# Cross-engine waits of the scalar engine in the state-space and stick-breaking phase of the fused two-block kernel

A Trainium2 kernel in raw Bass, reviewed for correctness before it was run.

## The reference

~~~python
import math
import jax, jax.numpy as jnp
from jax import lax
import numpy as np
D_MODEL = 1024
BATCH = 1
SEQ = 256
DEPTH = 1
CHUNK = 64
D_SSM = D_MODEL // 2
SSM_GROUP = 16
N_GROUPS = D_SSM // SSM_GROUP
STATE = 64
N_HEADS = 8
HEAD_DIM = 64
D_ATTN = N_HEADS * HEAD_DIM
D_IN = D_SSM + 3 * D_ATTN
D_FF = 4 * D_MODEL
Q_BLOCK = 128
EPS = 1e-6
DT_MIN = 1e-3
DT_MAX = 1e-1
def rmsnorm(x, g):
    xf = x.astype(jnp.float32)
    y = xf * lax.rsqrt(jnp.mean(xf * xf, axis=-1, keepdims=True) + EPS)
    return (y * g.astype(jnp.float32)).astype(x.dtype)
def s5_branch(u, A_re, A_im, log_dt, B_re, B_im, C_re, C_im, D_skip, w_glu, b_glu):
    f32 = jnp.float32
    bsz, seq, _ = u.shape
    uf = u.astype(f32)
    ug = uf.reshape(bsz, seq, N_GROUPS, SSM_GROUP)
    lam = lax.complex(A_re.astype(f32), A_im.astype(f32))
    dt = jnp.exp(log_dt.astype(f32))[:, None]
    a_bar = jnp.exp(lam * dt)
    b_bar = ((a_bar - 1.0) / lam)[..., None] * lax.complex(B_re.astype(f32), B_im.astype(f32))
    bu = lax.complex(jnp.einsum('bsgc,gpc->bsgp', ug, b_bar.real),
                     jnp.einsum('bsgc,gpc->bsgp', ug, b_bar.imag))
    a = jnp.broadcast_to(a_bar, (1, seq, N_GROUPS, STATE))
    def combine(left, right):
        a_l, b_l = left
        a_r, b_r = right
        return a_r * a_l, a_r * b_l + b_r
    _, states = lax.associative_scan(combine, (a, bu), axis=1)
    y = (jnp.einsum('bsgp,gcp->bsgc', states.real, C_re.astype(f32))
         - jnp.einsum('bsgp,gcp->bsgc', states.imag, C_im.astype(f32)))
    y = y.reshape(bsz, seq, D_SSM) + D_skip.astype(f32) * uf
    y = jax.nn.gelu(y)
    y = y * jax.nn.sigmoid(y @ w_glu.astype(f32) + b_glu.astype(f32))
    return y.astype(u.dtype)
def stick_breaking_attention(q, k, v):
    f32 = jnp.float32
    bsz, seq, nh, dh = q.shape
    nb = seq // Q_BLOCK
    qb = q.astype(f32).reshape(bsz, nb, Q_BLOCK, nh, dh).transpose(1, 0, 2, 3, 4)
    kf = k.astype(f32)
    vf = v.astype(f32)
    key_pos = jnp.arange(seq)
    scale = HEAD_DIM ** -0.5
    def one_block(args):
        blk, q_blk = args
        q_pos = blk * Q_BLOCK + jnp.arange(Q_BLOCK)
        z = jnp.einsum('bqhd,bkhd->bhqk', q_blk, kf) * scale
        mask = key_pos[None, :] < q_pos[:, None]
        log_fail = jnp.where(mask, jax.nn.log_sigmoid(-z), 0.0)
        after = lax.cumsum(log_fail, axis=3, reverse=True) - log_fail
        log_w = jax.nn.log_sigmoid(z) + after
        w = jnp.where(mask, jnp.exp(log_w), 0.0)
        return jnp.einsum('bhqk,bkhd->bqhd', w, vf)
    out = lax.map(one_block, (jnp.arange(nb), qb))
    return out.transpose(1, 0, 2, 3, 4).reshape(bsz, seq, nh * dh).astype(q.dtype)
def first_inputs(seed: int = 0) -> dict:
    key = jax.random.key(seed)
    ks = jax.random.split(key, 22)
    f32 = jnp.float32
    def nrm(k, shape, scale):
        return jax.random.normal(k, shape, f32) * scale
    x = nrm(ks[0], (BATCH, SEQ, D_MODEL), 1.0)
    norm_mix = 1.0 + nrm(ks[1], (DEPTH, D_MODEL), 0.02)
    w_in = nrm(ks[2], (DEPTH, D_MODEL, D_IN), D_MODEL ** -0.5)
    A_re = -0.5 + nrm(ks[3], (DEPTH, N_GROUPS, STATE), 0.01)
    A_im = jnp.pi * jnp.arange(STATE, dtype=f32) + nrm(ks[4], (DEPTH, N_GROUPS, STATE), 0.01)
    log_dt = jax.random.uniform(ks[5], (DEPTH, N_GROUPS), f32, math.log(DT_MIN), math.log(DT_MAX))
    B_re = nrm(ks[6], (DEPTH, N_GROUPS, STATE, SSM_GROUP), (2 * SSM_GROUP) ** -0.5)
    B_im = nrm(ks[7], (DEPTH, N_GROUPS, STATE, SSM_GROUP), (2 * SSM_GROUP) ** -0.5)
    C_re = nrm(ks[8], (DEPTH, N_GROUPS, SSM_GROUP, STATE), STATE ** -0.5)
    C_im = nrm(ks[9], (DEPTH, N_GROUPS, SSM_GROUP, STATE), STATE ** -0.5)
    D_skip = nrm(ks[10], (DEPTH, D_SSM), 1.0)
    w_glu = nrm(ks[11], (DEPTH, D_SSM, D_SSM), D_SSM ** -0.5)
    b_glu = nrm(ks[12], (DEPTH, D_SSM), 0.02)
    w_up_ssm = nrm(ks[13], (DEPTH, D_SSM, D_MODEL), D_SSM ** -0.5)
    w_up_attn = nrm(ks[14], (DEPTH, D_ATTN, D_MODEL), D_ATTN ** -0.5)
    w_gate = nrm(ks[15], (DEPTH, D_MODEL, 2 * D_MODEL), D_MODEL ** -0.5)
    b_gate = nrm(ks[16], (DEPTH, 2 * D_MODEL), 0.02)
    w_out = nrm(ks[17], (DEPTH, D_MODEL, D_MODEL), D_MODEL ** -0.5)
    norm_mlp = 1.0 + nrm(ks[18], (DEPTH, D_MODEL), 0.02)
    w_ff1 = nrm(ks[19], (DEPTH, D_MODEL, D_FF), D_MODEL ** -0.5)
    w_ff2 = nrm(ks[20], (DEPTH, D_FF, D_MODEL), D_FF ** -0.5)
    norm_final = 1.0 + nrm(ks[21], (D_MODEL,), 0.02)
    return {"x": x, "norm_mix": norm_mix, "w_in": w_in, "A_re": A_re, "A_im": A_im,
            "log_dt": log_dt, "B_re": B_re, "B_im": B_im, "C_re": C_re, "C_im": C_im,
            "D_skip": D_skip, "w_glu": w_glu, "b_glu": b_glu, "w_up_ssm": w_up_ssm,
            "w_up_attn": w_up_attn, "w_gate": w_gate, "b_gate": b_gate, "w_out": w_out,
            "norm_mlp": norm_mlp, "w_ff1": w_ff1, "w_ff2": w_ff2, "norm_final": norm_final}
def first_block(x, norm_mix, w_in, A_re, A_im, log_dt, B_re, B_im, C_re, C_im, D_skip, w_glu, b_glu,
              w_up_ssm, w_up_attn, w_gate, b_gate, w_out, norm_mlp, w_ff1, w_ff2, norm_final):
    h = x
    bsz, seq, _ = x.shape
    for l in range(DEPTH):
        u = rmsnorm(h, norm_mix[l])
        proj = u @ w_in[l]
        u_ssm, q, k, v = jnp.split(proj, [D_SSM, D_SSM + D_ATTN, D_SSM + 2 * D_ATTN], axis=-1)
        y_ssm = s5_branch(u_ssm, A_re[l], A_im[l], log_dt[l], B_re[l], B_im[l], C_re[l], C_im[l],
                          D_skip[l], w_glu[l], b_glu[l])
        y_attn = stick_breaking_attention(q.reshape(bsz, seq, N_HEADS, HEAD_DIM),
                                          k.reshape(bsz, seq, N_HEADS, HEAD_DIM),
                                          v.reshape(bsz, seq, N_HEADS, HEAD_DIM))
        gates = jax.nn.sigmoid((u @ w_gate[l] + b_gate[l]).astype(jnp.float32)).astype(u.dtype)
        g_ssm, g_attn = jnp.split(gates, 2, axis=-1)
        merged = g_ssm * (y_ssm @ w_up_ssm[l]) + g_attn * (y_attn @ w_up_attn[l])
        h = h + merged @ w_out[l]
        hid = jax.nn.relu(rmsnorm(h, norm_mlp[l]) @ w_ff1[l])
        h = h + (hid * hid) @ w_ff2[l]
    return rmsnorm(h, norm_final)
DEPTH_2 = 2
CONF_WIDTH = 512
CONF_KERNEL = 31
SC_WIDTH = 512
SC_KERNEL = 3
MLA_HEADS = 8
QK_NOPE = 64
QK_ROPE = 32
V_HEAD = 64
Q_LORA = 384
KV_LORA = 256
MLA_WIDTH = MLA_HEADS * V_HEAD
ROPE_THETA = 10000.0
N_BRANCH = 3
LN_EPS = 1e-5
RMS_EPS = 1e-6
DEEPNORM_ALPHA = (2 * DEPTH_2) ** 0.25
DEEPNORM_BETA = (8 * DEPTH_2) ** -0.25
ADA_SCALE = 0.5
IN_SIZES = (2 * CONF_WIDTH, CONF_WIDTH, 3 * SC_WIDTH, SC_WIDTH, Q_LORA, KV_LORA, QK_ROPE, MLA_WIDTH, N_BRANCH * D_MODEL)
D_IN_2 = 2 * CONF_WIDTH + CONF_WIDTH + 3 * SC_WIDTH + SC_WIDTH + Q_LORA + KV_LORA + QK_ROPE + MLA_WIDTH + N_BRANCH * D_MODEL
def layer_norm(x, g, b):
    x32 = x.astype(jnp.float32)
    mu = jnp.mean(x32, axis=-1, keepdims=True)
    var = jnp.mean(jnp.square(x32 - mu), axis=-1, keepdims=True)
    y = (x32 - mu) * lax.rsqrt(var + LN_EPS)
    return (y * g.astype(jnp.float32) + b.astype(jnp.float32)).astype(x.dtype)
def rms_norm(x, g):
    x32 = x.astype(jnp.float32)
    y = x32 * lax.rsqrt(jnp.mean(jnp.square(x32), axis=-1, keepdims=True) + RMS_EPS)
    return (y * g.astype(jnp.float32)).astype(x.dtype)
def causal_depthwise_conv(x, w):
    k_width, ch = w.shape
    return lax.conv_general_dilated(
        x, w.astype(x.dtype)[:, None, :], window_strides=(1,), padding=((k_width - 1, 0),),
        dimension_numbers=("NWC", "WIO", "NWC"), feature_group_count=ch)
def rope_tables(positions):
    inv_freq = ROPE_THETA ** (-jnp.arange(0, QK_ROPE, 2, dtype=jnp.float32) / QK_ROPE)
    ang = positions.astype(jnp.float32)[..., None] * inv_freq
    return jnp.cos(ang), jnp.sin(ang)
def apply_rope(x, cos, sin):
    cos = cos.astype(x.dtype)
    sin = sin.astype(x.dtype)
    x1, x2 = jnp.split(x, 2, axis=-1)
    return jnp.concatenate([x1 * cos - x2 * sin, x2 * cos + x1 * sin], axis=-1)
def causal_block_attention(q, k, v):
    b, s, h, dv = v.shape
    scale = (QK_NOPE + QK_ROPE) ** -0.5
    key_idx = jnp.arange(s)
    def one_block(i):
        start = i * Q_BLOCK
        qb = lax.dynamic_slice_in_dim(q, start, Q_BLOCK, axis=1)
        sc = jnp.einsum("bqhd,bkhd->bhqk", qb, k, preferred_element_type=jnp.float32) * scale
        q_idx = start + jnp.arange(Q_BLOCK)
        mask = key_idx[None, :] <= q_idx[:, None]
        sc = jnp.where(mask[None, None], sc, -jnp.inf)
        p = jax.nn.softmax(sc, axis=-1).astype(v.dtype)
        return jnp.einsum("bhqk,bkhd->bqhd", p, v)
    out = lax.map(one_block, jnp.arange(s // Q_BLOCK))
    return out.transpose(1, 0, 2, 3, 4).reshape(b, s, h, dv)
def hybrid_layer(x, c_act, cos, sin, w_ada, b_ada, w_in, conv_a_w, conv_a_b, ln_a_g, ln_a_b, w_a_out,
                 conv_b_w, w_b_out, q_norm_g, kv_norm_g, w_uq, w_ukv, w_c_out, w_o, ln_g, ln_b):
    b, s, _ = x.shape
    ada = c_act @ w_ada + b_ada
    shift, scale, gate = jnp.split(ada, 3, axis=-1)
    u = x * (1.0 + scale[:, None, :]) + shift[:, None, :]
    proj = jnp.einsum("bsd,dp->bsp", u, w_in)
    split_pts = [int(v) for v in np.cumsum(IN_SIZES)[:-1]]
    a_in, a_gate, b_in, b_gate, q_lat, kv_lat, k_rope, c_gate, merge_logits = jnp.split(proj, split_pts, axis=-1)
    a1, a2 = jnp.split(a_in, 2, axis=-1)
    a = a1 * jax.nn.sigmoid(a2)
    a = causal_depthwise_conv(a, conv_a_w) + conv_a_b
    a = jax.nn.silu(layer_norm(a, ln_a_g, ln_a_b))
    y_a = jnp.einsum("bsc,cd->bsd", a * jax.nn.silu(a_gate), w_a_out)
    xb, gb, gc = jnp.split(b_in, 3, axis=-1)
    yb = gb * causal_depthwise_conv(gc * xb, conv_b_w)
    y_b = jnp.einsum("bsc,cd->bsd", yb * jax.nn.silu(b_gate), w_b_out)
    q = jnp.einsum("bsr,rk->bsk", rms_norm(q_lat, q_norm_g), w_uq).reshape(b, s, MLA_HEADS, QK_NOPE + QK_ROPE)
    q_nope, q_pe = jnp.split(q, [QK_NOPE], axis=-1)
    q_pe = apply_rope(q_pe, cos[:, :, None, :], sin[:, :, None, :])
    kv = jnp.einsum("bsr,rk->bsk", rms_norm(kv_lat, kv_norm_g), w_ukv).reshape(b, s, MLA_HEADS, QK_NOPE + V_HEAD)
    k_nope, v = jnp.split(kv, [QK_NOPE], axis=-1)
    k_pe = apply_rope(k_rope, cos, sin)[:, :, None, :]
    qf = jnp.concatenate([q_nope, q_pe], axis=-1)
    kf = jnp.concatenate([k_nope, jnp.broadcast_to(k_pe, (b, s, MLA_HEADS, QK_ROPE))], axis=-1)
    o = causal_block_attention(qf, kf, v).reshape(b, s, MLA_WIDTH)
    y_c = jnp.einsum("bsc,cd->bsd", o * jax.nn.silu(c_gate), w_c_out)
    g_a, g_b, g_c = jnp.split(jax.nn.sigmoid(merge_logits), N_BRANCH, axis=-1)
    m = g_a * y_a + g_b * y_b + g_c * y_c
    out = jnp.einsum("bsd,de->bse", m, w_o)
    return layer_norm(DEEPNORM_ALPHA * x + gate[:, None, :] * out, ln_g, ln_b)
def second_inputs(seed: int = 0) -> dict:
    key = jax.random.key(seed)
    ks = jax.random.split(key, 24)
    L, D = DEPTH_2, D_MODEL
    def nrm(k, shape, scale):
        return jax.random.normal(k, shape, dtype=jnp.float32) * scale
    x = nrm(ks[0], (BATCH, SEQ, D), 1.0)
    c = nrm(ks[1], (BATCH, D), 1.0)
    offsets = jax.random.randint(ks[2], (BATCH, 1), 0, 1024, dtype=jnp.int32)
    positions = (jnp.arange(SEQ, dtype=jnp.int32)[None, :] + offsets).astype(jnp.int32)
    return {
        "x": x,
        "c": c,
        "positions": positions,
        "w_ada": nrm(ks[3], (L, D, 3 * D), ADA_SCALE * D ** -0.5),
        "b_ada": nrm(ks[4], (L, 3 * D), 0.02),
        "w_in": nrm(ks[5], (L, D, D_IN_2), D ** -0.5),
        "conv_a_w": nrm(ks[6], (L, CONF_KERNEL, CONF_WIDTH), CONF_KERNEL ** -0.5),
        "conv_a_b": nrm(ks[7], (L, CONF_WIDTH), 0.02),
        "ln_a_g": 1.0 + nrm(ks[8], (L, CONF_WIDTH), 0.02),
        "ln_a_b": nrm(ks[9], (L, CONF_WIDTH), 0.02),
        "w_a_out": nrm(ks[10], (L, CONF_WIDTH, D), DEEPNORM_BETA * CONF_WIDTH ** -0.5),
        "conv_b_w": nrm(ks[11], (L, SC_KERNEL, SC_WIDTH), SC_KERNEL ** -0.5),
        "w_b_out": nrm(ks[12], (L, SC_WIDTH, D), DEEPNORM_BETA * SC_WIDTH ** -0.5),
        "q_norm_g": 1.0 + nrm(ks[13], (L, Q_LORA), 0.02),
        "kv_norm_g": 1.0 + nrm(ks[14], (L, KV_LORA), 0.02),
        "w_uq": nrm(ks[15], (L, Q_LORA, MLA_HEADS * (QK_NOPE + QK_ROPE)), Q_LORA ** -0.5),
        "w_ukv": nrm(ks[16], (L, KV_LORA, MLA_HEADS * (QK_NOPE + V_HEAD)), KV_LORA ** -0.5),
        "w_c_out": nrm(ks[17], (L, MLA_WIDTH, D), DEEPNORM_BETA * MLA_WIDTH ** -0.5),
        "w_o": nrm(ks[18], (L, D, D), DEEPNORM_BETA * D ** -0.5),
        "ln_g": 1.0 + nrm(ks[19], (L, D), 0.02),
        "ln_b": nrm(ks[20], (L, D), 0.02),
    }
def second_block(x, c, positions, w_ada, b_ada, w_in, conv_a_w, conv_a_b, ln_a_g, ln_a_b, w_a_out,
              conv_b_w, w_b_out, q_norm_g, kv_norm_g, w_uq, w_ukv, w_c_out, w_o, ln_g, ln_b):
    c_act = jax.nn.silu(c)
    cos, sin = rope_tables(positions)
    h = x
    for l in range(DEPTH_2):
        h = hybrid_layer(h, c_act, cos, sin, w_ada[l], b_ada[l], w_in[l], conv_a_w[l], conv_a_b[l],
                         ln_a_g[l], ln_a_b[l], w_a_out[l], conv_b_w[l], w_b_out[l], q_norm_g[l],
                         kv_norm_g[l], w_uq[l], w_ukv[l], w_c_out[l], w_o[l], ln_g[l], ln_b[l])
    return h
def setup_inputs(seed=0):
    out = dict(first_inputs(seed))
    for name, value in second_inputs(seed + 1).items():
        if name != "x":
            out[name + "_2"] = value
    return out
def reference(
    x, norm_mix, w_in, A_re, A_im, log_dt, B_re, B_im, C_re, C_im, D_skip, w_glu, b_glu,
    w_up_ssm, w_up_attn, w_gate, b_gate, w_out, norm_mlp, w_ff1, w_ff2, norm_final, c_2,
    positions_2, w_ada_2, b_ada_2, w_in_2, conv_a_w_2, conv_a_b_2, ln_a_g_2, ln_a_b_2,
    w_a_out_2, conv_b_w_2, w_b_out_2, q_norm_g_2, kv_norm_g_2, w_uq_2, w_ukv_2, w_c_out_2,
    w_o_2, ln_g_2, ln_b_2,
):
    x = first_block(
        x, norm_mix, w_in, A_re, A_im, log_dt, B_re, B_im, C_re, C_im, D_skip, w_glu, b_glu,
        w_up_ssm, w_up_attn, w_gate, b_gate, w_out, norm_mlp, w_ff1, w_ff2, norm_final,
    )
    return second_block(
        x, c_2, positions_2, w_ada_2, b_ada_2, w_in_2, conv_a_w_2, conv_a_b_2, ln_a_g_2,
        ln_a_b_2, w_a_out_2, conv_b_w_2, w_b_out_2, q_norm_g_2, kv_norm_g_2, w_uq_2, w_ukv_2,
        w_c_out_2, w_o_2, ln_g_2, ln_b_2,
    )
_drawn_inputs = setup_inputs
def setup_inputs(seed=0):
    import zlib
    import numpy as np
    out = dict(_drawn_inputs(seed))
    spreads = {}
    factors = {'norm_mix': 5.242,
     'A_re': 200.0,
     'A_im': 3.214,
     'log_dt': 3.423,
     'B_re': 4.565,
     'B_im': 4.572,
     'C_re': 4.59,
     'C_im': 4.588,
     'b_glu': 8.0,
     'b_gate': 8.0,
     'norm_mlp': 3.313,
     'norm_final': 2.754,
     'b_ada_2': 8.0,
     'conv_a_w_2': 3.494,
     'conv_a_b_2': 8.0,
     'ln_a_g_2': 8.0,
     'ln_a_b_2': 8.0,
     'w_a_out_2': 3.21,
     'q_norm_g_2': 8.0,
     'kv_norm_g_2': 8.0,
     'w_uq_2': 8.0,
     'w_ukv_2': 4.176,
     'w_c_out_2': 4.274}
    for name, (base, spread) in spreads.items():
        noise = np.random.default_rng([zlib.crc32(name.encode()), seed]).standard_normal(out[name].shape)
        drawn = base * np.exp(spread * noise) if base else spread * noise
        out[name] = __import__('jax').numpy.asarray(drawn.astype(out[name].dtype))
    for name, factor in factors.items():
        out[name] = (out[name] * factor).astype(out[name].dtype)
    return out
~~~

## The kernel before

This version passed the check below.

Parts that the change does not touch are left out, as marked.

~~~python
import math
from contextlib import ExitStack
import numpy as np
import concourse.bass as bass
from concourse import mybir
F32 = mybir.dt.float32
F32R = mybir.dt.float32r
I32 = mybir.dt.int32
ALU = mybir.AluOpType
ACT = mybir.ActivationFunctionType
AX = mybir.AxisListType
P = 128
T = 256
D = 1024
KT = D // P
W = 512
WT = W // P
HEADS = 8
DH = 64
DFF = 4 * D
GROUPS, CIN, STATE = 32, 16, 64
PAIRS = GROUPS // 2
CONV_A, CONV_B = 31, 3
CONV_PARTS = 8
CONV_STEP = -(-CONV_A // CONV_PARTS)
NOPE, ROPE = 64, 32
QK = NOPE + ROPE
QL, KVL = 384, 256
LAYERS = 2
RMS_EPS, LN_EPS = 1e-6, 1e-5
ALPHA = (2 * LAYERS) ** 0.25
SCALE2 = QK ** -0.5
BIG = 3.0e38
A1, A2, AG = 0, W, 2 * W
XB, GB, GC, BG = 3 * W, 4 * W, 5 * W, 6 * W
CQ = 7 * W
CKV = CQ + QL
CKR = CKV + KVL
CG = CKR + ROPE
CM = CG + W
COL = {}
# ... lines 42 to 51 left out
NPAR = _at
ADA = LAYERS * 3 * D // 256
FOUR = 4
FINE, COARSE = 32, T // 32
ADA_PARTS = ((0, 14), (14, 17), (17, 20), (20, 24))
RAW = 4
HL = 3
SLOT = 2048
LN2_HI, LN2_LO = 0.693359375, -2.12194440e-4
TWO_PI = (6.28125, 1.9350051879882812e-3, 3.0199159819e-7)
PI_IN = 3.1415925
ROUND = 12582912.0
def schedule():
# ... lines 65 to 125 left out
    for m in range(HEADS + 1):
# ... lines 127 to 129 left out
        if m < HEADS:
            step("stick_soft", m)
            step("state", 2 * m)
            step("stick_fails", m)
        step("ada_turn", m)
        if m + 1 < HEADS:
            step("stick_scores", m + 1)
        if m < HEADS:
            step("bu", 2 * m + 1)
            panel("gate", 0, m, "w_gate", 0, 256 * m, KT, 256, 1)
        if 2 * m + 2 < PAIRS:
            step("bu", 2 * m + 2)
        if m:
# ... lines 143 to 145 left out
        if m < HEADS:
            step("state", 2 * m + 1)
        if m in (2, 4):
            step("table", f + 1)
# ... lines 150 to 155 left out
        if m < HEADS:
            ada_panel(m + 1)
            step("ada_take", m + 1)
    step("split", "ctx")
    ada_panel(9)
    step("ada_take", 9)
# ... lines 162 to 302 left out
PANELS, ORDER = schedule()
SPLIT = [q for q in PANELS if q["split"]]
# ... lines 305 to 308 left out
ROOTS = [("norm", 0), ("norm", 1), ("norm", 2)]
for _l in range(LAYERS):
    ROOTS += [("lat_q", _l), ("lat_kv", _l), ("var_a", _l), ("var", _l)]
SUMS = [("norm", 0), ("norm", 1), ("norm", 2)]
for _l in range(LAYERS):
    SUMS += [("lat", _l), ("mean_a", _l), ("var_a", _l), ("mean", _l), ("var", _l)]
def build(nc, t, out, marks, dry):
    ctx = ExitStack()
    with ctx:
        sems = {}
        counts = {}
        def sem(name):
            if name not in sems:
                sems[name] = ctx.enter_context(nc.semaphore(name))
# ... lines 323 to 355 left out
        def sb(name, shape, dt=F32):
            return ctx.enter_context(nc.sbuf_tensor(name, shape, dt))
        def bank(name):
            return ctx.enter_context(nc.psum_tensor(name, [P, 512], F32))
# ... lines 360 to 394 left out
        AREA = 18110
# ... lines 396 to 423 left out
        coarse = cut(2, 16, COARSE)
        decay = cut(PAIRS)
        ramp = cut(FINE)
        spare = cut(80)
# ... lines 428 to 436 left out
        cross = rows5[:, 2 * T:4 * T].rearrange("p (a b c) -> p a b c", a=2, b=COARSE)
        wave = [[waves[:, WT * (2 * n + i):WT * (2 * n + i) + WT, :] for i in range(2)] for n in range(2)]
        ct_neg = [root[:, 0, :].rearrange("p (a b) -> p a b", a=2), rows5[:, 4 * T:5 * T].rearrange("p (a b) -> p a b", a=2)]
        yv = tmp[:, 0:4, :]
# ... lines 441 to 480 left out
        OPERANDS = {
            "u0": u_operand(tmp, "rows", None),
            "ctx": v_operand(context1, 0, WT, None, None),
            "y": v_operand(yv, 1, WT, "rows", None),
            "yg": v_operand(yv, 0, WT, "rows", groups_of("up_attn")[-1]),
            "u1": u_operand(merged, "rows", groups_of("gate")[-1]),
            "u2": u_operand(tmp, "rows", groups_of("out")[-1]),
        }
        for l in range(LAYERS):
            OPERANDS["u", l] = u_operand(tmp, "rows", groups_of("ff1")[-1] if l == 0 else groups_of("w_o", 0)[-1])
            OPERANDS["ql", l] = v_operand(q_lat, 1, 3, "rows",
                                          groups_of("ff2")[-1] if l == 0 else groups_of("branch0", 0)[-1])
            OPERANDS["kvl", l] = v_operand(kv_lat, 0, 2, "rows",
                                           groups_of("ff2")[-1] if l == 0 else groups_of("branch2", 0)[-1])
            OPERANDS["b", l] = v_operand(bconv, 1, WT, "bg", groups_of("uq", l)[-1])
            OPERANDS["a", l] = v_operand(acc, 1, WT, "rows", groups_of("branch1", l)[-1])
            OPERANDS["c", l] = v_operand(cgate, 0, WT, "rows", groups_of("ukv", l)[-1])
            OPERANDS["m", l] = u_operand(mer, "merge0", groups_of("merge0", l)[-1])
        FUSED = ("u0", "u2", ("u", 0), ("u", 1))
        USES = {"ssm": "u0", "q": "u0", "k": "u0", "v": "u0", "gate": "u0", "up_attn": "ctx", "glu": "y",
                "up_ssm": "yg", "out": "u1", "ff1": "u2"}
        def operand_of(q):
            if q["job"] in USES:
                return USES[q["job"]]
            own = {"uq": "ql", "ukv": "kvl", "branch1": "b", "branch0": "a", "branch2": "c", "w_o": "m"}
            return own.get(q["job"], "u"), q["layer"]
        def sums_before(key):
            if key == ("norm", 1):
                return sem("state"), over("state", PAIRS - 1)
            key = SUMS[SUMS.index(key) - 1]
            name = "nmean" if key[0] in ("mean_a", "mean") else "root"
            return sem(name), over(name, ("lat_kv", key[1]) if key[0] == "lat" else key)
        def next_splits(at, ahead):
            passed = sum(q["split"] for q in PANELS[:at])
            within = RAW if PANELS[at]["split"] else 2
            while ahead[0] < min(passed + HL, len(SPLIT)) and SPLIT[ahead[0]]["index"] < at + within:
                yield SPLIT[ahead[0]]
                ahead[0] += 1
        def first_splits(n, ahead):
            while ahead[0] < n:
                yield SPLIT[ahead[0]]
                ahead[0] += 1
        block = ctx.enter_context(nc.Block())
        @block.sync
        def _(sp):
            for j in range(4):
                sp.dma_start(h[:, 2 * j:2 * j + 2, :], t["x_t"].rearrange("(k p) n -> p k n", p=P)[:, 2 * j:2 * j + 2, :]
                             ).then_inc(sem(f"x_landed{j}"), 16)
            for q in PANELS:
                n = q["index"] % RAW
                if q["index"] >= RAW:
                    past = PANELS[q["index"] - RAW]
                    if past["split"]:
                        sp.wait_ge(*slot_free(past))
                    else:
                        sp.wait_ge(sem("groups"), past["g"] + 1)
                w = t[q["name"]][q["layer"], q["row"]:q["row"] + P * q["kt"], q["col"]:q["col"] + q["cols"]]
                sp.dma_start(slot(raw, q), w.rearrange("(k p) n -> p k n", p=P)).then_inc(sem(f"raw{n}"), 16)
            for j in range(4):
                sp.wait_ge(sem("affine"), over("affine", LAYERS - 1, 2 * j + 1))
                sp.dma_start(out.rearrange("(k p) n -> p k n", p=P)[:, 2 * j:2 * j + 2, :],
                             h[:, 2 * j:2 * j + 2, :]).then_inc(sem("stored"), 16)
            sp.wait_ge(sem("stored"), 4 * 16)
        @block.gpsimd
        def _(pool):
            c = Count("const")
            pool.dma_start(par[:, :], t["params"]).then_inc(sem("par_landed"), 16)
            pool.dma_start(bst, t["b_state"]).then_inc(sem("s5_landed"), 16)
            pool.dma_start(ct, t["c_state"]).then_inc(sem("s5_landed"), 16)
            pool.dma_start(pos[NOPE:QK, :], t["positions"].partition_broadcast(ROPE)).then_inc(sem("pos_landed"), 16)
            pool.memset(ones[:, :], 1.0).then_inc(*c.event("const", "ones"))
            pool.memset(nones[:, :], -1.0).then_inc(*c.step())
            pool.memset(ident[:, :], 0.0).then_inc(*c.step())
            pool.memset(mask1[:, :], 1.0).then_inc(*c.step())
            pool.memset(neg1[:, :], 0.0).then_inc(*c.step())
            pool.memset(mask2[:, :], 0.0).then_inc(*c.step())
            pool.memset(ntri[:, :], -1.0).then_inc(*c.step())
            pool.memset(rot[:, :], 0.0).then_inc(*c.step())
            pool.wait_ge(*c.last)
            pool.affine_select(out=ident[:, :], in_=ident[:, :], compare_op=ALU.not_equal, fill=1.0,
                                      base=0, pattern=[[-1, P]], channel_multiplier=1).then_inc(*c.step())
            pool.affine_select(out=ntri[:, :], in_=ntri[:, :], compare_op=ALU.is_ge, fill=0.0,
                                      base=0, pattern=[[-1, P]], channel_multiplier=1).then_inc(*c.step())
            for lo, w in ((0, 256), (256, 128)):
                pool.affine_select(out=mask1[:, lo:lo + w], in_=mask1[:, lo:lo + w], compare_op=ALU.is_gt,
                                          fill=0.0, base=0, pattern=[[1, w]], channel_multiplier=-1).then_inc(*c.step())
                pool.affine_select(out=neg1[:, lo:lo + w], in_=neg1[:, lo:lo + w], compare_op=ALU.is_gt,
                                          fill=-BIG, base=0, pattern=[[1, w]], channel_multiplier=-1).then_inc(*c.step())
            for lo in (0, 256):
                pool.affine_select(out=mask2[:, lo:lo + P], in_=mask2[:, lo:lo + P], compare_op=ALU.is_ge,
                                          fill=-BIG, base=0, pattern=[[-1, P]], channel_multiplier=1).then_inc(*c.step())
            half_rope = ROPE // 2
            for sign, base in ((-1.0, -half_rope), (1.0, half_rope)):
                pool.wait_ge(*c.last)
                pool.affine_select(out=rot[NOPE:QK, :], in_=rot[NOPE:QK, :], compare_op=ALU.not_equal,
                                          fill=sign, base=base, pattern=[[-1, ROPE]], channel_multiplier=1).then_inc(*c.step())
            pool.wait_ge(*c.last)
            pool.memset(sums[:, :, :], 0.0).then_inc(*c.event("const", "all"))
            k = Count("wave_step")
            def table(f, _):
                if f == 0:
                    pool.wait_ge(sem("base"), over("base"))
                if f >= 2:
                    pool.wait_ge(sem("state"), over("state", FOUR * (f - 2) + FOUR - 1))
                for half in range(2):
                    pairs = slice(FOUR * f + 2 * half, FOUR * f + 2 * half + 2)
                    wide = [P, 2, COARSE, FINE]
                    fc, fs = (fine[:, i, pairs, :].unsqueeze(2).broadcast_to(wide) for i in range(2))
                    cc, cs = (coarse[:, i, pairs, :].unsqueeze(3).broadcast_to(wide) for i in range(2))
                    wc, ws = (w[:, 2 * half:2 * half + 2, :].rearrange("p a (b c) -> p a b c", b=COARSE) for w in wave[f % 2])
                    for w, a, b, op in ((wc, (fc, cc), (fs, cs), ALU.subtract), (ws, (fs, cc), (fc, cs), ALU.add)):
                        pool.wait_ge(*k.last)
                        pool.tensor_tensor(w, *a, ALU.mult).then_inc(*k.step())
                        pool.wait_ge(*k.last)
                        pool.tensor_tensor(cross, *b, ALU.mult).then_inc(*k.step())
                        pool.wait_ge(*k.last)
                        pool.tensor_tensor(w, w, cross, op).then_inc(*(k.event("wave", f) if half and w is ws else k.step()))
            for kind, a, _ in ORDER:
                if kind == "table":
                    table(a, _)
        @block.scalar
        def _(act):
            c = Count("act")
            ahead = [0]
            def fn(out_, in_, func, **kw):
                act.wait_ge(*c.last)
                return act.activation(out_, in_, func, **kw)
            def split_ahead(n, _):
                high_halves(first_splits(n, ahead))
            def silu(_, __):
                act.wait_ge(sem("par_landed"), 16)
                act.wait_ge(sem("const"), over("const", "all"))
                fn(silu_c[:, :], col("c", 0, KT), ACT.Sigmoid).then_inc(*c.event("c_sig"))
            def high_halves(some):
                for q in some:
                    act.wait_ge(*landed(q))
                    if q["s"] >= HL:
                        past = SPLIT[q["s"] - HL]
                        act.wait_ge(sem("groups"), past["g"] + past["groups"] - 1 + 1)
                        act.wait_ge(*slot_free(past))
                    n = q["kt"] * q["cols"]
                    act.activation(w_hi[:, q["s"] % HL, 0:n], raw[:, q["index"] % RAW, 0:n], ACT.Copy).then_inc(*c.event("w_hi", q["s"]))
            def take(g, dst, src, func=ACT.Copy, **kw):
                act.wait_ge(sem("groups"), g + 1)
                act.wait_ge(*c.last)
                act.activation(dst, src, func, **kw).then_inc(*c.bank_free(g))
            def square_root(key, region, mean_of, eps, which=0):
                act.wait_ge(sem("stats"), over("stats", ("lat", key[1]) if key[0] in ("lat_q", "lat_kv") else key))
                if key[0] != "norm" or key[1]:
                    act.wait_ge(sem("rstd"), over("rstd", ROOTS[ROOTS.index(key) - 1]))
                fn(root[:, which, :], p_s[:, region * T:region * T + T], ACT.Sqrt, bias=eps,
                   scale=1.0 / mean_of).then_inc(*c.event("root", key))
            def split(key, _):
                o = OPERANDS[key]
                if o["after"] is not None:
                    act.wait_ge(sem("groups"), o["after"] + 1)
                if isinstance(key, tuple) and key[0] == "u":
                    l = key[1]
                    act.wait_ge(sem("scale1"), over("scale1", l))
                    for j in range(KT):
                        if l == 0:
                            act.wait_ge(sem("h_rows"), over("h_rows", j))
                        else:
                            act.wait_ge(sem("ln_rows"), over("ln_rows", l - 1, j // 2))
                        fn(u_hi[:, j, :], h[:, j, :], ACT.Identity, bias=shift1[:, j:j + 1],
                           scale=scale1[:, j:j + 1]).then_inc(*(c.event("hi", key, j // 2) if j % 2 else c.step()))
                    return
                if key == "ctx":
                    act.wait_ge(sem("state"), over("state", PAIRS - FOUR - 1))
                for j, (a, b) in enumerate(o["pieces"]):
                    if o["ready"] == "rows":
                        act.wait_ge(sem("rows"), over("rows", key, j))
                    elif o["ready"]:
                        act.wait_ge(sem("gt_used"), over("gt_used", find(o["ready"], key[1], j if len(o["pieces"]) > 1 else 1)["gt"]))
                    fn(o["hi"][:, a:b, :], o["src"][:, a:b, :], ACT.Copy).then_inc(*c.event("hi", key, j))
            def norm_squares(k, j):
                if k == 0:
                    act.wait_ge(sem(f"x_landed{j}"), 16)
                else:
                    for s, v in emptied([groups_of("out" if k == 1 else "ff2")[j - 4]]):
                        act.wait_ge(s, v)
                fn(tmp[:, 2 * j:2 * j + 2, :], h[:, 2 * j:2 * j + 2, :], ACT.Square).then_inc(*c.event("squares", ("norm", k), j))
            def norm(k, _):
                square_root(("norm", k), 0, D, RMS_EPS)
            def ada_take(i, _):
                if i:
                    act.wait_ge(sem("ada_turned"), over("ada_turned", i - 1))
                g = find("ada", i // 12, i % 12)["g"]
                take(g, root[:, 1, :], pg[g % 2][:, 0:256])
            def panel(p, _):
                q = PANELS[p]
                job, l, n, g = q["job"], q["layer"], q["n"], q["g"]
                high_halves(next_splits(p, ahead))
                both = pair(pg[g % 2][:, :])
                if job == "ssm":
                    take(g, ussm[:, 2 * n:2 * n + 2, :], both)
                elif job == "q":
                    take(g, q1[:, 2 * n:2 * n + 2, :], both, scale=DH ** -0.5)
                elif job == "k":
                    take(g, k1[:, 2 * n:2 * n + 2, :], both)
                elif job == "v":
                    take(g, v1[:, :, 256 * n:256 * n + 256], both)
                elif job == "gate":
                    act.wait_ge(sem("groups"), g + 1)
                    if n == 6:
                        act.wait_ge(sem("wave"), over("wave", 3))
                    fn(gates[:, 2 * n, :], both[:, 0, :], ACT.Sigmoid, bias=col("b_gate", 2 * n)).then_inc(*c.step())
                    take(g, gates[:, 2 * n + 1, :], both[:, 1, :], ACT.Sigmoid, bias=col("b_gate", 2 * n + 1))
                elif job == "glu":
                    for i in range(2):
                        b = pair(pg[(g + i) % 2][:, :])
                        act.wait_ge(sem("groups"), g + i + 1)
                        act.wait_ge(sem("lo"), over("lo", "y", 0))
                        fn(yt[:, 2 * i, :], b[:, 0, :], ACT.Sigmoid, bias=col("b_glu", 2 * i)).then_inc(*c.step())
                        take(g + i, yt[:, 2 * i + 1, :], b[:, 1, :], ACT.Sigmoid, bias=col("b_glu", 2 * i + 1))
                elif job == "ff1":
                    f, f2 = 4 * (n % 2), 4 * (n % 2) + 2
                    for s, v in emptied([g]):
                        act.wait_ge(s, v)
                    if n >= 2:
                        act.wait_ge(sem("ff_lo"), over("ff_lo", n - 2))
                    fn(tmp[:, f2:f2 + 2, :], tmp[:, f:f + 2, :], ACT.Square).then_inc(*c.step())
                    ch = n // 2
                    past = groups_of("ff2")[4 * (ch - 2) + 3] if ch >= 2 else groups_of("glu" if ch == 0 else "up_ssm")[-1]
                    act.wait_ge(sem("groups"), past + 1)
                    fn(v_hi[(ch + 1) % 2][:, 2 * (n % 2):2 * (n % 2) + 2, :], tmp[:, f2:f2 + 2, :], ACT.Copy).then_inc(*c.event("ff_hi", n))
                elif job == "q_lat":
                    take(g, q_lat[:, 2 * n:2 * n + q["cols"] // P, :], both[:, 0:q["cols"] // P, :])
                elif job == "kv_lat":
                    take(g, kv_lat, both)
                elif job == "k_rope":
                    take(g, kpe[NOPE:QK, :], pg[g % 2][NOPE:QK, 0:T])
                elif job == "a2":
                    take(g, acc[:, 2 * n:2 * n + 2, :], both, ACT.Sigmoid)
                elif job == "uq":
                    for i in range(2):
                        a = 4 * n + 2 * i
                        take(g + i, qf[0:QK, a:a + 2, :], pair(pg[(g + i) % 2][0:QK, :]))
                elif job == "ukv":
                    for i in range(4):
                        take(g + i, kf[0:NOPE, 2 * i:2 * i + 2, :], pair(pg[(g + i) % 2][0:NOPE, :]))
                    for i in range(2):
                        take(g + 4 + i, v2[:, i, :], pg[(g + 4 + i) % 2][:, :])
                elif job == "xb":
                    take(g, xbv[:, 2 * n:2 * n + 2, :], both)
                elif job in ("cg", "ag", "bg"):
                    gt_free(q["gt"])
                    act.wait_ge(sem("groups"), g + 1)
                    fn(gtmp[:, q["gt"] % 2, :], pg[g % 2][:, :], ACT.Sigmoid).then_inc(*c.event("sigmoid", q["gt"]))
                elif job in ("branch0", "branch1", "branch2"):
                    before = {"branch1": None, "branch2": "merge1", "branch0": "merge2"}[job]
                    for i in range(2):
                        a = 4 * n + 2 * i
                        if before:
                            act.wait_ge(sem("gt_used"), over("gt_used", find(before, l, a // 2)["gt"]))
                        take(g + i, ybr[:, a:a + 2, :], pair(pg[(g + i) % 2][:, :]))
                elif job in ("merge0", "merge1", "merge2"):
                    gt_free(q["gt"])
                    take(g, gtmp[:, q["gt"] % 2, :], pg[g % 2][:, :], ACT.Sigmoid)
            def gt_free(k):
                if k >= 2:
                    past = next(q for q in PANELS if q["gt"] == k - 2)
                    if past["job"] in ("cg", "ag"):
                        for s, v in emptied([past["g"]]):
                            act.wait_ge(s, v)
                    else:
                        act.wait_ge(sem("gt_used"), over("gt_used", k - 2))
            def s5_sines(_, __):
                act.wait_ge(sem("angle"), over("angle"))
                fn(small[:, 20:22, :], small[:, 18:20, :], ACT.Sin).then_inc(*c.event("sines"))
                act.wait_ge(sem("phase"), over("phase"))
                fn(swing, phase, ACT.Sin, scale=0.5).then_inc(*c.step())
                fn(fine[:, 1], phase[:, :, 0:FINE], ACT.Sin).then_inc(*c.step())
                fn(coarse[:, 1], phase[:, :, FINE:], ACT.Sin).then_inc(*c.step())
                fn(swing, swing, ACT.Square).then_inc(*c.event("half_squares"))
            def s5_turn(_, __):
                act.wait_ge(sem("bt_ps"), over("bt_ps"))
                for k, b in enumerate((p_bu, p_z)):
                    fn(bt[:, k, :, :], b[:, :].rearrange("p (a n) -> p a n", a=4), ACT.Copy).then_inc(*c.event("bt", k))
            def s5_y(f, _):
                act.wait_ge(sem("y_rows"), over("y_rows", f))
                fn(y1, yv[:, f, :], ACT.Square).then_inc(*c.event("y_sq", f))
            def s5_inner(f, _):
                act.wait_ge(sem("y_inner"), over("y_inner", f))
                fn(y1, y1, ACT.Sigmoid, scale=2 * math.sqrt(2 / math.pi)).then_inc(*c.event("y_sig", f))
            def stick_scores(hd, _):
                act.wait_ge(sem("z"), over("z", hd))
                if hd:
                    act.wait_ge(sem("soft"), over("soft", hd - 1))
                fn(stick[0], p_z[:, 0:384], ACT.Abs).then_inc(*c.step())
                fn(stick[0], stick[0], ACT.Exp, scale=-1.0).then_inc(*c.step())
                fn(stick[0], stick[0], ACT.Ln, bias=1.0).then_inc(*c.event("log1p", hd))
            def stick_weights(hd, _):
                act.wait_ge(sem("logw"), over("logw", hd))
                fn(stick[2 + hd % 2], stick[2 + hd % 2], ACT.Exp).then_inc(*c.event("w_stick", hd))
            def stick_out(hd, _):
                if hd % 2:
                    i = hd // 2
                    act.wait_ge(sem("o_stick"), over("o_stick", hd))
                    fn(context1[:, i, :], p_o[:, T * (i % 2):T * (i % 2) + T], ACT.Copy).then_inc(*c.event("ctx", i))
            def rope_tables(_, __):
                act.wait_ge(sem("rope_angle"), over("rope_angle"))
                fn(rsin[NOPE:QK], rsin[NOPE:QK], ACT.Sin).then_inc(*c.step())
                fn(rcos[NOPE:QK], rcos[NOPE:QK], ACT.Sin).then_inc(*c.event("rope_sines"))
            def prescale(l, _):
                act.wait_ge(sem("rows"), over("rows", ("u", l), 3))
                fn(h[:, :, :], h[:, :, :], ACT.Copy, scale=ALPHA).then_inc(*c.event("alpha_h", l))
            def latent_sums(l, _):
                fn(lat_sq[:, 0:3, :], q_lat, ACT.Square).then_inc(*c.step())
                fn(lat_sq[:, 3:5, :], kv_lat, ACT.Square).then_inc(*c.event("squares", ("lat", l)))
            def latent_norm(l, _):
                square_root(("lat_q", l), 0, QL, RMS_EPS, 0)
                square_root(("lat_kv", l), 1, KVL, RMS_EPS, 1)
            def scores(l, hd):
                b = hd % 2
                act.wait_ge(sem("nmax"), over("nmax", l, hd))
                for tt, (lo, hi) in enumerate(((0, P), (P, 3 * P))):
                    fn(soft[:, b, lo:hi], soft[:, b, lo:hi], ACT.Exp,
                       bias=nmax[:, b, tt:tt + 1], scale=SCALE2, accum_out=sums[:, b, tt:tt + 1]).then_inc(*c.event("probs", l, hd, tt))
            def turn(l, hd):
                act.wait_ge(sem("turned"), over("turned", l, hd))
                fn(soft_t[:, hd % 2, :], p_c[:, 0:384], ACT.Copy).then_inc(*c.event("probs_t", l, hd))
            def ln_a_var(l, _):
                act.wait_ge(sem("centred_a"), over("centred_a", l))
                fn(tmp[:, 0:4, :], acc, ACT.Square).then_inc(*c.event("squares", ("var_a", l)))
                square_root(("var_a", l), 1, W, LN_EPS)
            def ln_a_out(l, _):
                for j in range(WT):
                    act.wait_ge(sem("a_affine"), over("a_affine", l, j))
                    fn(tmp[:, j, :], acc[:, j, :], ACT.Sigmoid).then_inc(*c.event("a_sig", l, j))
            def ln_centre(l, _):
                for j in range(4):
                    act.wait_ge(sem("centred"), over("centred", l, j))
                    fn(tmp[:, 2 * j:2 * j + 2, :], h[:, 2 * j:2 * j + 2, :], ACT.Square).then_inc(*c.event("squares", ("var", l), j))
            def ln(l, _):
                square_root(("var", l), 1, D, LN_EPS)
            def ln_affine(l, _):
                for j in range(KT):
                    if l < LAYERS - 1:
                        act.wait_ge(sem("rows"), over("rows", ("u", l + 1), j // 2))
                        fn(h[:, j, :], h[:, j, :], ACT.Identity, bias=rest_b[:, j:j + 1],
                           scale=rest_g[:, j:j + 1]).then_inc(*(c.event("alpha_h", l + 1) if j == KT - 1 else c.step()))
                    else:
                        act.wait_ge(sem("ln_rows"), over("ln_rows", l, j // 2))
                        fn(h[:, j, :], h[:, j, :], ACT.Identity,
                           bias=col(("ln_b", l), j), scale=col(("ln_g", l), j)).then_inc(*c.event("affine", l, j))
            steps = dict(split_ahead=split_ahead, silu=silu, norm_squares=norm_squares, norm=norm, ada_take=ada_take, ln_centre=ln_centre,
                         ln_affine=ln_affine, split=split, panel=panel, s5_sines=s5_sines, s5_turn=s5_turn, s5_y=s5_y, s5_inner=s5_inner,
                         stick_scores=stick_scores, stick_weights=stick_weights, stick_out=stick_out,
                         rope_tables=rope_tables, prescale=prescale, latent_sums=latent_sums,
                         latent_norm=latent_norm, scores=scores, turn=turn, ln_a_var=ln_a_var,
                         ln_a_out=ln_a_out, ln=ln)
            for kind, a, b in ORDER:
                if kind in steps:
                    steps[kind](a, b)
        @block.vector
        def _(dve):
            c = Count("dve")
            ahead = [0]
            def low_halves(some):
                for q in some:
                    dve.wait_ge(sem("w_hi"), over("w_hi", q["s"]))
                    if q["s"] >= HL:
                        past = SPLIT[q["s"] - HL]
                        dve.wait_ge(sem("groups"), past["g"] + past["groups"] - 1 + 1)
                    n = q["kt"] * q["cols"]
# ... lines 847 to 898 left out
            S = lambda k: small[:, k, :]
# ... lines 900 to 991 left out
            def turns(angle, dst, k):
# ... lines 993 to 997 left out
                ts(dst, dst, -PI_IN, PI_IN, ALU.max, ALU.min).then_inc(*c.step())
            def state(r, _):
                f = r // FOUR
                bank_ = pair((p_bu, p_s)[r % 2][:, :])
                cosine, sine = (w[:, r % FOUR, :] for w in wave[f % 2])
                first, second = states[2 * r % 8], states[(2 * r + 1) % 8]
                dve.wait_ge(sem("bu"), over("bu", r))
                dve.wait_ge(sem("wave"), over("wave", f))
                if r >= FOUR:
                    dve.wait_ge(sem("cx"), over("cx", (r - FOUR) // 2))
                tt(first, bank_, spread(sine, P, 2, T), ALU.mult).then_inc(*c.step())
                tt(bank_, bank_, spread(cosine, P, 2, T), ALU.mult).then_inc(*c.step())
# ... lines 1010 to 1015 left out
                tt(first, bank_, spread(cosine, P, 2, T), ALU.mult).then_inc(*c.step())
                tt(second, bank_, spread(sine, P, 2, T), ALU.mult).then_inc(*c.event("state", r))
            def s5_y(f, _):
                dve.wait_ge(sem("cx"), over("cx", 2 * f + 1))
# ... lines 1020 to 1249 left out
            dve.wait_ge(sem("const"), over("const", "all"))
            steps = dict(split_ahead=split_ahead, silu=silu, norm=norm, split=split, panel=panel, s5_angle=s5_angle, s5_prep=s5_prep, state=state, s5_y=s5_y,
                         s5_inner=s5_inner, s5_gelu=s5_gelu,
                         stick_soft=stick_soft, stick_weights=stick_weights,
# ... lines 1254 to 1261 left out
        def _(pe):
# ... lines 1263 to 1380 left out
            def bu(r, _):
# ... lines 1382 to 1384 left out
                if r >= 2:
                    pe.wait_ge(sem("state"), over("state", r - 2))
                else:
                    pe.wait_ge(sem("root"), over("root", ("norm", 0)))
                f, rows = r // FOUR, slice(32 * (r % FOUR), 32 * (r % FOUR) + 32)
                bank_ = (p_bu, p_s)[r % 2]
                for comp in range(2):
# ... lines 1392 to 1394 left out
            def s5_out(j, _):
                pe.wait_ge(sem("state"), over("state", 2 * j + 1))
                pe.wait_ge(sem("ct"), over("ct"))
                f = j // 2
                if f:
                    pe.wait_ge(sem("y_rows"), over("y_rows", f - 1))
                for i in range(4):
                    for r in (2 * j, 2 * j + 1):
                        rows = slice(32 * (r % FOUR), 32 * (r % FOUR) + 32)
                        first, second = states[2 * r % 8], states[(2 * r + 1) % 8]
                        c_re, c_im, c_neg = ct[:, 0, f, rows], ct[:, 1, f, rows], ct_neg[f // 2][:, f % 2, rows]
# ... lines 1406 to 1436 left out
            def stick_out(hd, _):
# ... lines 1438 to 1440 left out
                if hd >= 2:
                    pe.wait_ge(sem("ctx"), over("ctx", hd // 2 - 1))
                weighted_values(v1, stick[2 + hd % 2], hd).then_inc(*event("o_stick", hd))
            def latent_sums(l, _):
# ... lines 1445 to 1447 left out
            def rope(l, _):
# ... lines 1449 to 1454 left out
                for i in range(4):
# ... lines 1456 to 1458 left out
                    if i == 3:
                        pe.wait_ge(*((sem("rows"), over("rows", ("c", l - 1), 0)) if l else (sem("ctx"), over("ctx", 3))))
                    pe.matmul(b[rows, :], rot[rows, :], qf[rows, 2 * i:2 * i + 2, :], start=True, stop=True).then_inc(*event("rotated", l, 1 + i))
            def scores(l, hd):
# ... lines 1463 to 1504 left out
WEIGHTS = ["w_in", "w_glu", "w_up_ssm", "w_up_attn", "w_gate", "w_out", "w_ff1", "w_ff2", "w_ada_2", "w_in_2",
# ... lines 1506 to 1508 left out
def lay_out(x):
# ... lines 1510 to 1518 left out
    for n in ("A_re", "A_im"):
        put(n, np.asarray(x[n])[0].reshape(PAIRS, 2 * STATE).T)
    put("log_dt", np.repeat(np.asarray(x["log_dt"])[0].reshape(PAIRS, 2), STATE, axis=1).T)
    freq = np.float32(10000.0) ** (-np.arange(0, ROPE, 2, dtype=np.float32) / np.float32(ROPE))
    rows = np.zeros((P, 1), np.float32)
    rows[NOPE:QK, 0] = np.tile(freq, 2)
# ... lines 1525 to 1530 left out
    a["params"] = par
    b = [np.asarray(x[n])[0].reshape(PAIRS, 2 * STATE, CIN).transpose(1, 0, 2).reshape(P, PAIRS * CIN)
         for n in ("B_re", "B_im")]
    a["b_state"] = np.ascontiguousarray(np.stack(b, 1))
    c = np.zeros((2, STATE, 2, PAIRS, 2, CIN), np.float32)
    for i, n in enumerate(("C_re", "C_im")):
        v = np.asarray(x[n])[0].reshape(PAIRS, 2, CIN, STATE)
        for g in range(2):
            c[g, :, i, :, g, :] = v[:, g].transpose(2, 0, 1)
    a["c_state"] = np.ascontiguousarray(c.reshape(P, 2, 4, P))
    return a
def program(nc, arrays):
    t = {n: nc.dram_tensor(f"in_{n}", a.shape, mybir.dt.from_np(a.dtype), kind="ExternalInput").ap()
         for n, a in arrays.items()}
    out = nc.dram_tensor("out_t", (D, T), F32, kind="ExternalOutput").ap()
# ... lines 1546 to 1558 left out
~~~

## The change

The change trims the scalar engine's instruction stream in the phase where the S5 scan, the stick-breaking heads and the gate panels are interleaved. Waits on the vector engine's scan progress and on GPSIMD's rotation tables are dropped. The order of the schedule and the remaining semaphores are to carry those dependencies, so that the scalar engine evacuates gates and splits the attention context with fewer stalls.

~~~diff
--- before.py
+++ after.py
@@ -644,10 +644,8 @@
                             act.wait_ge(sem("ln_rows"), over("ln_rows", l - 1, j // 2))
                         fn(u_hi[:, j, :], h[:, j, :], ACT.Identity, bias=shift1[:, j:j + 1],
                            scale=scale1[:, j:j + 1]).then_inc(*(c.event("hi", key, j // 2) if j % 2 else c.step()))
                     return
-                if key == "ctx":
-                    act.wait_ge(sem("state"), over("state", PAIRS - FOUR - 1))
                 for j, (a, b) in enumerate(o["pieces"]):
                     if o["ready"] == "rows":
                         act.wait_ge(sem("rows"), over("rows", key, j))
                     elif o["ready"]:
@@ -681,10 +679,8 @@
                 elif job == "v":
                     take(g, v1[:, :, 256 * n:256 * n + 256], both)
                 elif job == "gate":
                     act.wait_ge(sem("groups"), g + 1)
-                    if n == 6:
-                        act.wait_ge(sem("wave"), over("wave", 3))
                     fn(gates[:, 2 * n, :], both[:, 0, :], ACT.Sigmoid, bias=col("b_gate", 2 * n)).then_inc(*c.step())
                     take(g, gates[:, 2 * n + 1, :], both[:, 1, :], ACT.Sigmoid, bias=col("b_gate", 2 * n + 1))
                 elif job == "glu":
                     for i in range(2):
~~~

## The check

The check is the build for the chip, then a run in the instruction-level simulator with its race detector on. The run must end, and the outputs must be finite and agree with the reference within bounds. The ways it can end:

A. it passes
B. a data race: two accesses to the same memory (SBUF, PSUM or DRAM) that nothing orders, a PSUM bank conflict among them
C. a semaphore race: a wait that different increments can meet, or an increment or clear that is not ordered with a wait and can change what the wait sees
D. deadlock or hang: instructions wait on each other for ever, whether the build finds the cycle, the simulator stops, or the run times out
E. NaN or inf turns up in an output or on the way
F. wrong values: finite, but they differ from the reference by more than the check allows
G. a read of memory that was never written or still holds another tile's data, or an access out of bounds
H. the build refuses the kernel: no space, an operand or instruction that the hardware rules do not allow, or a check of the builder such as low-precision accumulation
I. the chip stops the program with an error

## The review, before the run

Only waits are removed. Shapes, arithmetic, the increments and every wait target stay as they were, so the sole question is whether each removed edge is implied by another path.

**Context split (`state` 11).** `PAIRS - FOUR - 1` is 11, the last pair that reads `wave[0]` (tables 0 and 2). The wait suggests that the high half of `"ctx"` reuses that storage.
- The split stands after the whole `m` loop.
- By then the scalar engine has passed `act.wait_ge(sem("soft"), over("soft", hd - 1))` in `stick_scores(7)`, which needs soft 6.
- On the vector engine `stick_soft(6)` follows `state(11)`, which was issued at m = 5.
- `stick_weights(7)` then waits for `logw` 7, which should come after state 15.

This wait looks redundant.

**Gate panel 6 (`wave` 3).** Here ACT begins to write `gates[:, 12:14, :]`.
- The wait stood only at `n == 6`, so something that GPSIMD uses in `table(3)` should share gates 12 onward.
- The definition is in omitted lines, but the size fits: `fine` holds 2·16·32 = 1024 words, exactly gates 12 to 15 (4·256).
- In that layout the cosine half of `fine` fills gates 12 and 13. `table(3)` reads pairs 12 to 15 of it, words 384 to 511, which lie in gate 13.

Every route from GPSIMD's `wave` 3 to ACT's gate 6:
- GPSIMD publishes only `wave` in this phase. The visible waiter is `dve.wait_ge(sem("wave"), over("wave", f))`, first reached for f = 3 in `state(12)` at m = 6.
- `stick_scores(7)` on ACT precedes gate 6 and waits for soft 6. `stick_soft(6)` stands before `state(12)` on the vector engine, so this gives state 11 only.
- `act.wait_ge(sem("groups"), g + 1)` comes from PE. The last `bu` before that panel is `bu(13)`, which waits for `state` r − 2 = 11. `bu(14)`, which waits for state 12, is issued after the gate 6 panel.
- Weight halves: `next_splits` runs ahead. If gate panels are split, gate 6's low half is made at the gate 5 step, at m = 5. The `slot_free` waits concern older panels still.
- `ada_take(6)` at m = 5 waits for `ada_turned` 5, which is also too early.
- `table(3)` itself waits for state 7. That orders its start and says nothing of its end.

No visible edge places the end of `table(3)` before gate 6. Gate 7 would be covered, because `bu(14)` precedes its matmuls on PE. That explains why the wait was needed exactly at 6.

In time the table is probably finished long before: 12 GPSIMD operations of 512 elements start after state 7, and gate 6 is about three heads later. Values would then be right. The engines are ordered only through semaphores, however (the Trainium skill, "Trainium Architecture — The Big Picture"), and a detector that follows ordering would report the GPSIMD read against the ACT write.

**Checked and found safe.**
- Removing a wait cannot create a cycle, so no new hang.
- - No increment moved, so `over` counts still match.
- `fn` still chains on `c.last`, so ACT's own order is intact.
- Gate PSUM reads keep their `groups` waits and release through `take`.
- Reuse of `wave[0]` by `table(2)` and of `wave[1]` by `table(3)` keeps GPSIMD's own `state` waits.
- Numerics, shapes and initialisation are unchanged.

The least trusted place is the write of `gates[:, 12:14, :]` against `table(3)`. The main doubt is the omitted layout: if gates 12 onward no longer share storage with the table operands, the version passes.

Chances: A 21%, B 74%, C 1%, D 0.5%, E 0.5%, F 1.5%, G 1%, H 0.3%, I 0.2%.

Forecast: B

## The result

The version failed with a data race.

~~~text
RaceCondition: Single-core race (core 0)
WRITE(area) without proper synchronization with prior op READ(area) which is Pool instruction #69, but this WRITE is only synchronized with Pool instructions through #64.
Prior Instruction I-531 :  PL TensorTensor wait:S[wave_step]>=37 out=[dt.float32@rows5_set+512:[[1280, 128], [1, 512]]] in=[dt.float32@area_set+5504:[[18110, 128], [32, 2], [0, 8], [1, 32]], dt.float32@area_set+15072:[[18110, 128], [1, 16], [0, 32]]] op=AluOpType.mult  update:S[wave_step]++1
Current Instruction I-845 : ACT Activation wait:S[act]>=26 out=[dt.float32@area_set+5376:[[18110, 128], [1, 256]]] in=[dt.float32@pg1_set+256:[[512, 128], [1, 256]], dt.float32@par_set+21:[[491, 128], [1, 1]], 1, 0] func=ActivationFunctionType.Sigmoid  update:S[bank_free1]++1
~~~

## The repair

A later version passed the same check. Against the failing version:

~~~diff
--- before.py
+++ after.py
@@ -674,18 +674,20 @@
                     take(g, ussm[:, 2 * n:2 * n + 2, :], both)
                 elif job == "q":
                     take(g, q1[:, 2 * n:2 * n + 2, :], both, scale=DH ** -0.5)
                 elif job == "k":
                     take(g, k1[:, 2 * n:2 * n + 2, :], both)
                 elif job == "v":
                     take(g, v1[:, :, 256 * n:256 * n + 256], both)
                 elif job == "gate":
                     act.wait_ge(sem("groups"), g + 1)
+                    if n == 6:
+                        act.wait_ge(sem("wave"), over("wave", 3))
                     fn(gates[:, 2 * n, :], both[:, 0, :], ACT.Sigmoid, bias=col("b_gate", 2 * n)).then_inc(*c.step())
                     take(g, gates[:, 2 * n + 1, :], both[:, 1, :], ACT.Sigmoid, bias=col("b_gate", 2 * n + 1))
                 elif job == "glu":
                     for i in range(2):
                         b = pair(pg[(g + i) % 2][:, :])
                         act.wait_ge(sem("groups"), g + i + 1)
                         act.wait_ge(sem("lo"), over("lo", "y", 0))
                         fn(yt[:, 2 * i, :], b[:, 0, :], ACT.Sigmoid, bias=col("b_glu", 2 * i)).then_inc(*c.step())
                         take(g + i, yt[:, 2 * i + 1, :], b[:, 1, :], ACT.Sigmoid, bias=col("b_glu", 2 * i + 1))
~~~

## Why

The fault is the removal of these two lines from the `gate` job on the scalar engine:

`if n == 6:` / `act.wait_ge(sem("wave"), over("wave", 3))`

They made the scalar engine wait until GPSIMD had finished `table(3)` before overwriting storage that the table still reads.

**The write.** The message gives an ACT Sigmoid writing 256 words at `area_set+5376`, reading the second half of `pg1` and incrementing `bank_free1`. That is the shape of `take(g, gates[:, 2 * n + 1, :], both[:, 1, :], ACT.Sigmoid, ...)`.

**The read.** Pool #69 multiplies into `rows5_set+512`. That is `cross`, which starts at `2 * T`. It reads two pairs of 32 words at `area_set+5504`, broadcast over 8 coarse steps, which is an operand built from `fine`. Words 5504 to 5567 lie inside 5376 to 5631.

**Which operation.**
- A table issues 12 operations: eleven `k.step()` and a final `k.event("wave", f)`.
- If the event counts on `wave` alone (the body of `Count` is left out), three tables leave `wave_step` at 33.
- A wait for 37 is then the fifth operation of `table(3)`: half 0, `cross` = `fc` times `cs`, pairs 12 and 13.
- The message agrees. If #64 is the last operation of `table(2)`, #69 is the fifth after it.
- Pair 12 of the cosine half is 12·32 = 384 words in, so `fine` starts at 5120 and the written tile starts 256 words after it. With `fine` on gate 12, the written tile is gate 13 and n is 6.

**Why nothing else orders them.**
- Before gate 6, the scalar engine has waited for soft 6 in `stick_scores(7)`. `stick_soft(6)` follows `state(11)` on the vector engine and precedes `state(12)`.
- `state(8)` to `state(11)` wait for `wave` 2, so the scalar engine is ordered after `table(2)`. That matches "only synchronized with Pool instructions through #64".
- The vector engine first waits for `wave` 3 in `state(12)`. The tensor engine learns of `state(12)` in `bu(14)`, which is issued after the gate 6 panel. The `groups` wait therefore does not carry it.
- Gate 7 comes after `bu(14)` and is covered, which also rules out n = 7 for the reported write.
- Gate 12 passed silently. Under this layout it overlies cosine pairs 0 to 7, which among the four tables only `table(0)` and `table(1)` read.

**The repair.** It restores exactly these two lines, and that version passes the same check. The wait is a real edge from the last operation of `table(3)` to the scalar engine, so it cures the fault and does not merely hide the report. It stands ahead of gate 12, one write earlier than the conflict needs.

**The other removed wait.** `act.wait_ge(sem("state"), over("state", PAIRS - FOUR - 1))` before the context split is not restored, and the check passes. It had nothing to do with this failure, and the remaining waits were enough for the detector.

**Not settled.** The definitions of `gates` and `fine` are left out, so the layout is inferred from the addresses. Other operations of `table(3)` should read the same gate tile, and the message does not say why it names #69. It also does not show how far apart in time the read and the write were.

## On a chip

It could do harm: the Trainium skill, "Trainium Architecture — The Big Picture", says that the engines synchronise only through semaphores and that unsynchronised access to the same memory is a real hazard. If `table(3)` ran late, it would take sigmoid values for cosines, and the wave tables for some or all of pairs 12 to 15 would be finite and wrong. Whether timing ever allows this is not shown; the code lets the table start after `state` 7, well before gate 6, and no chip run is given.

## The review in hindsight

The review named both the cause and the letter. The deciding step was to list "Every route from GPSIMD's `wave` 3 to ACT's gate 6" and to find each one too early: soft 6 gives only `state(11)`, and `bu(14)` "is issued after the gate 6 panel". The tool's "through #64" agrees with that.

It also inferred the aliasing from the place of the wait and the sizes: "words 384 to 511, which lie in gate 13". The reported offset, 5504 − 5376 = 128 words into the written tile, is where pair 12 falls in that layout.

It judged the context wait redundant, and the passing version without that wait bears this out. Part of that argument rested on "which should come after state 15", an ordering in left-out lines; the earlier part, soft 6 after `state(11)`, was enough by itself.

Its remark that the table is "probably finished long before" is neither confirmed nor refuted by the run. The review rightly did not let it decide.

## What to carry to other kernels

When a wait is removed, take each access it protected and list every remaining semaphore path from that access to the later conflicting one, with the event number that each path reaches. A path that ends one event short does not order that access, even if the timing looks generous. A wait placed on a single trip of a loop often marks where storage starts to be reused, so work out what shares those bytes. Two waits removed together must be judged separately: here one was redundant and the other was the only edge.
